# A change to a kernel

A Trainium2 kernel in raw Bass. Each change is traced through the code before it is run; then its result is given, and at the end why.

## The inputs

From the reference program:

~~~python
D_MODEL = 1024
BATCH = 1
SEQ = 1024
DEPTH = 2
CTX_LEN = 256
GRID_W = 64
WIN_HEADS = 8
WIN_KV_HEADS = 2
WIN_GROUP = WIN_HEADS // WIN_KV_HEADS
WIN_HEAD_DIM = 64
WINDOW = 128
BAND_BLOCK = 128
MLA_HEADS = 8
MLA_Q_RANK = 384
MLA_KV_RANK = 256
MLA_NOPE_DIM = 64
MLA_ROPE_DIM = 32
MLA_V_DIM = 64
QUERY_BLOCK = 128
N_EXPERTS = 16
CAPACITY_FACTOR = 2
EXPERT_FF = 1024
ROPE_THETA = 10000.0
LN_EPS = 1e-5
RMS_EPS = 1e-6
NEG_INF = -1e30
ALPHA = (2 * DEPTH) ** 0.25
BETA = (8 * DEPTH) ** -0.25
N_BRANCH = 2
WIN_Q_W = WIN_HEADS * WIN_HEAD_DIM
WIN_KV_W = WIN_KV_HEADS * WIN_HEAD_DIM
MLA_OUT_W = MLA_HEADS * MLA_V_DIM
WIN_SCALE = WIN_HEAD_DIM ** -0.5
MLA_SCALE = (MLA_NOPE_DIM + MLA_ROPE_DIM) ** -0.5
KEY_SIZES = [WIN_KV_W, WIN_KV_W, MLA_KV_RANK, MLA_ROPE_DIM]
QUERY_SIZES = [WIN_Q_W, MLA_Q_RANK, N_BRANCH * D_MODEL]
KEY_COLS = sum(KEY_SIZES)
IN_COLS = KEY_COLS + sum(QUERY_SIZES)
kernel_name = "hybrid_dit_gqa_mla_ecmoe"
_drawn_inputs = setup_inputs
def setup_inputs(seed: int = 0) -> dict:
    key = jax.random.key(seed)
    ks = jax.random.split(key, 24)
    f32 = jnp.float32
    L, D = DEPTH, D_MODEL
    def nrm(k, shape, scale):
        return jax.random.normal(k, shape, f32) * scale
    def gain(k, shape):
        return 1.0 + 0.02 * jax.random.normal(k, shape, f32)
    return {
        "x": nrm(ks[0], (BATCH, SEQ, D), 1.0),
        "c": nrm(ks[1], (BATCH, D), 1.0),
        "ctx": nrm(ks[2], (BATCH, CTX_LEN, D), 1.0),
        "c_ctx": nrm(ks[3], (D,), 1.0),
        "w_ada": nrm(ks[4], (L, D, 6 * D), 0.5 * D ** -0.5),
        "b_ada": nrm(ks[5], (L, 6 * D), 0.02),
        "w_in": nrm(ks[6], (L, D, IN_COLS), D ** -0.5),
        "attn_sink": nrm(ks[7], (L, WIN_HEADS), 0.5),
        "mla_q_norm": gain(ks[8], (L, MLA_Q_RANK)),
        "mla_kv_norm": gain(ks[9], (L, MLA_KV_RANK)),
        "w_uq": nrm(ks[10], (L, MLA_Q_RANK, MLA_HEADS * (MLA_NOPE_DIM + MLA_ROPE_DIM)), MLA_Q_RANK ** -0.5),
        "w_ukv": nrm(ks[11], (L, MLA_KV_RANK, MLA_HEADS * (MLA_NOPE_DIM + MLA_V_DIM)), MLA_KV_RANK ** -0.5),
        "w_oa": nrm(ks[12], (L, WIN_Q_W, D), WIN_Q_W ** -0.5),
        "w_ob": nrm(ks[13], (L, MLA_OUT_W, D), MLA_OUT_W ** -0.5),
        "w_out": nrm(ks[14], (L, D, D), BETA * D ** -0.5),
        "ln1_g": gain(ks[15], (L, D)),
        "ln1_b": nrm(ks[16], (L, D), 0.02),
        "w_router": nrm(ks[17], (L, D, N_EXPERTS), D ** -0.5),
        "w_exp_gate": nrm(ks[18], (L, N_EXPERTS, D, EXPERT_FF), D ** -0.5),
        "w_exp_up": nrm(ks[19], (L, N_EXPERTS, D, EXPERT_FF), D ** -0.5),
        "w_exp_down": nrm(ks[20], (L, N_EXPERTS, EXPERT_FF, D), BETA * EXPERT_FF ** -0.5),
        "ln2_g": gain(ks[21], (L, D)),
        "ln2_b": nrm(ks[22], (L, D), 0.02),
    }
def setup_inputs(seed=0):
    import zlib
    import numpy as np
    out = dict(_drawn_inputs(seed))
    spreads = {}
    factors = {'ctx': 8.0,
     'c_ctx': 4.205,
     'b_ada': 8.0,
     'attn_sink': 64.0,
     'mla_q_norm': 8.0,
     'mla_kv_norm': 8.0,
     'w_uq': 8.0,
     'w_oa': 2.807,
     'w_ob': 2.815}
    for name, (base, spread) in spreads.items():
        noise = np.random.default_rng([zlib.crc32(name.encode()), seed]).standard_normal(out[name].shape)
        drawn = base * np.exp(spread * noise) if base else spread * noise
        out[name] = __import__('jax').numpy.asarray(drawn.astype(out[name].dtype))
    for name, factor in factors.items():
        out[name] = (out[name] * factor).astype(out[name].dtype)
    return out
~~~

## The kernel

This version passes the check below. Parts that the changes do not touch are left out, as marked.

~~~python
from contextlib import ExitStack
import concourse.bass as bass
import numpy as np
from concourse import mybir
F32 = mybir.dt.float32
U32 = mybir.dt.uint32
ALU = mybir.AluOpType
ACT = mybir.ActivationFunctionType
AX = mybir.AxisListType
P = 128
D = 1024
KD = D // P
CTX, SEQ = 256, 1024
TOK = CTX + SEQ
TC, TT = CTX // P, TOK // P
# ... lines 16 to 18 left out
MH, NOPE, ROPE, MV = 8, 64, 32, 64
QR, KVR = 384, 256
MQ = NOPE + ROPE
# ... lines 22 to 24 left out
LN_EPS, RMS_EPS, NEG = 1e-5, 1e-6, -1e30
ALPHA = float((2 * DEPTH) ** 0.25)
WSCALE = float(WD ** -0.5)
MSCALE = float(MQ ** -0.5)
C_KA, C_CKV, C_KR, C_QA, C_CQ, C_G = 0, 256, 512, 544, 1056, 1440
NPJ = C_G
def ds(i, n):
    return slice(i, i + n) if isinstance(i, int) else bass.ds(i, n)
class Sems:
    def __init__(self, sems, before=None):
        self.sems, self.before = sems, before or {}
    def __getitem__(self, name):
        return self.sems[name]
    def __call__(self, name, n):
# ... lines 39 to 45 stand in the diff
    n |= {k: TT for k in "h_a h_d p1 p2 p0 rms rstd norm latT latc_a latc_d used_d ropeW kr kn qro tW qW_cp ka_cp".split()}
    n |= {k: 2 * TT for k in "xT ukv uq tK tQ kT_cp qM_cp".split()}
    n |= {k: 16 * pairs for k in "sM sW mxM mxW pM pW".split()}
    n |= {k: KD * chunks for k in "g sg mrg".split()}
    n |= {k: 16 * tiles for k in "xr_in x1_st z_st".split()}
    n |= {k: tiles for k in "es tot y y_mid y_used lnv lnr lnb lnn x1 h2a h2d zs z_set rt rt_cp st2 sq2 rs2 n2 g2".split()}
    n |= {k: 2 * tiles for k in "osb fT fcp x1T mst".split()}
    n |= {k: 1 for k in "sm_m sm_e aff affT topk sel sel_cp".split()}
    n |= {k: E for k in "stage_g stage_s xa xd".split()}
    n |= {k: 16 * E * g for k in "gat sc".split()}
    n |= {k: 8 * E for k in "au sil act yt".split()}
    n |= {k: 4 * E for k in "yc_a yc_d".split()}
    n |= {k: 2 * E for k in "xgT bk ylat".split()}
    n["yctx"] = 2 * E * ctx
    return n
def build(nc, a, out):
    with ExitStack() as ctx:
# ... lines 63 to 66 left out
        qM_d = dram("q_latent_attn", (TT, MQ, MH * P))
        qW_d = dram("q_window", (TT, P, 4 * P))
# ... lines 69 to 73 left out
        PS = ctx.enter_context(nc.psum_tensor("PS", [P, 8, 512], F32))
# ... lines 75 to 90 left out
        R = 512
# ... lines 92 to 99 left out
        w_uq = at(R + 11520, 3, MH * MQ)
# ... lines 101 to 107 left out
        ksb = at(R + 20480, MH, MQ)
        qsb = at(R + 21248, MH, MQ)
# ... lines 110 to 116 left out
        V = at(O + 10240, TT, MH * MV)
        kaZ = at(O + 15360, WKV, TOK + P)
        va = at(O + 18176, TT + 1, WKV * WD)
        tabs = at(O + 25728, TT, 192)
# ... lines 121 to 126 left out
        qMt = at(R + 15360, 2, MH, P)
        qWt = at(R + 17408, 2, 4, P)
        mask = at(R + 18432, 2, 640)
        osb = at(R + 19712, 2, 512)
# ... lines 131 to 145 left out
        logit = at(O + 22656, TT, E)
        afft = at(O + 22816, TT, E)
# ... lines 148 to 171 left out
        TL = [list(range(TT)), list(range(TC, TT))]
        NT = [len(t) for t in TL]
        NPAIR = [n // 2 for n in NT]
# ... lines 175 to 180 left out
        counts = layer_counts(TT, NCH[0], 32 + 4 * 80, 1)
        own = sems(counts)
        L = [Sems(own), Sems(own, counts)]
        block = ctx.enter_context(nc.Block())
        def x_rows(l, t):
            if l:
                return xs_d[ds(t * P, P), :]
            if isinstance(t, int) and t < TC:
                return a["ctx"][0, t * P:(t + 1) * P, :]
            return a["x"][0, ds((t - TC) * P, P), :]
        def tiles(eng, body, first=0):
            for t in range(first, TC):
                body(t, t, False)
            with eng.Fori(TC, TT - 1) as t:
                body(t, t, False)
            body(TT - 1, TT - 1, True)
        def kind(t):
            return 1 if isinstance(t, int) and t < TC else 0
        def mod_bc(l, v, part):
# ... lines 200 to 212 stand in the diff
                body(0, 0, None, 0)
            with eng.Fori(0, 3) as i:
                body(i + 1 - l, TC + i * 2, i, i + 1)
            body(4 - l, TC + 6, 3, None)
        HEADS = [(j // 8, j % 8) for j in range(16)] + [(0, 0)]
        def nchunks(k, full):
            return (3, 2)[k] if full else 1
        def chunk_count(j, k, full):
            return j * (nchunks(0, full) + nchunks(1, full)) + k * nchunks(0, full)
        def chunks_before(l, p, lp):
            if lp is None:
                return 0
            return p * 80 if l else (p - 1) * 80 + 32
        def peeled(eng, n, body):
            body(0)
            with eng.Fori(1, n) as i:
                body(i)
        def with_first(eng, body):
            body(0, False)
            body(1, False)
            with eng.Fori(2, E - 1) as e:
                body(e, False)
            body(E - 1, True)
        @block.sync
        def _(sp):
            def ld(dst, src, sem):
                sp.dma_start(dst, src).then_inc(sem, 16)
# ... lines 240 to 260 left out
            def ada_chunk(l, i):
                for u in range(2):
                    j = l * 12 + i * 2 + u
                    if not isinstance(j, int) or j >= 2:
                        sp.wait_ge(G["ada"], j - 1)
                    cols = ds((i * 2 + u) * 512, 512)
                    ld(adaw[l][:, u], a["w_ada"][l].rearrange("(k p) n -> p k n", p=P)[:, :, cols], G[f"ada_in{u}"])
                    ld(adab[l][0:1, u, :], a["b_ada"][l:l + 1, cols], G[f"ada_in{u}"])
            def ada_weights(l):
                w = proj_weights(0)
                for i in range(6):
                    ada_chunk(l, i)
                    for dst, src in w[i * len(w) // 6:(i + 1) * len(w) // 6]:
                        ld(dst, src, L[0]["wp_in"])
                ld(xb, x_rows(0, 0), L[0]["x_in"])
            def ada_rows(l):
                sp.wait_ge(G["mod_st0"], 16 * 6 * (l + 1))
                sp.wait_ge(G["mod_st1"], 16 * 6 * (l + 1))
                ld(mrow[0:96, l, :], mod_d[l], G["modr_in"])
            ada_weights(0)
            for l in range(DEPTH):
                s = L[l]
                if l:
                    sp.wait_ge(*L[l - 1]("au", 8 * E))
                    for dst, src in proj_weights(l):
                        ld(dst, src, s["wp_in"])
                    sp.wait_ge(*L[l - 1]("sc", 32 * E))
                ld(tabs, a["rope"].rearrange("(t p) n -> p t n", p=P), s["wp_in"])
# ... lines 289 to 291 left out
                def keep_x(t):
                    sp.wait_ge(*L[0]("g2", t + 1))
                    ld(xs_d[ds(t * P, P), :], xb, L[0]["out_st"])
                if l:
                    keep_x(0)
                def step(t, n, last):
                    sp.wait_ge(*s("h_a", t + 1))
                    sp.wait_ge(*s("h_d", t + 1))
                    ld(hT_d[:, :, ds(t * P, P)], hts, s["h_st"])
                    if not last and l == 0:
                        sp.wait_ge(*s("xT", 2 * t + 2))
                        ld(xb, x_rows(l, t + 1), s["x_in"])
                    if not last and l:
                        keep_x(t + 1)
                    sp.wait_ge(*s("qW_cp", t + 1))
                    ld(qW_d[ds(t, 1)].rearrange("o p n -> (o p) n"), qWs.rearrange("p a b -> p (a b)"), s["qW_st"])
# ... lines 308 to 317 stand in the diff
                        if not (isinstance(p, int) and p == 0):
# ... lines 319 to 332 stand in the diff
                        f = i * 2 + u
                        if not isinstance(i, int):
                            sp.wait_ge(*s("g", (f - 1) * NCH[l]))
                        wg = w[:, :, C_G:C_G + 2 * D].rearrange("p k (g n) -> p k g n", g=2)
                        ld(mwt[:, u, 0:8, :], wg[:, :, 0, ds(f * P, P)], s[f"mw_in{u}"])
                        ld(mwt[:, u, 8:16, :], wg[:, :, 1, ds(f * P, P)], s[f"mw_in{u}"])
                        ld(mwt[:, u, 16:20, :], a["w_oa"][l].rearrange("(k p) n -> p k n", p=P)[:, :, ds(f * P, P)], s[f"mw_in{u}"])
                        ld(mwt[:, u, 20:24, :], a["w_ob"][l].rearrange("(k p) n -> p k n", p=P)[:, :, ds(f * P, P)], s[f"mw_in{u}"])
                weights(0)
                sp.wait_ge(*s("pv", 32 * NPAIR[l]))
                for ci, (c0, cn) in enumerate(CH[l]):
                    ld(hTr[:, :, c0:c0 + cn], hT_d[:, :, c0:c0 + cn], s[f"hT_in{ci}"])
                with sp.Fori(1, 4) as i:
                    weights(i)
                ld(w_o, a["w_out"][l].rearrange("(k p) n -> p k n", p=P), s["wo_in"])
                def ring_load(e, c):
# ... lines 349 to 352 left out
                    v = src[ds(e, 1)].rearrange("o (k p) n -> p (o k) n", p=P)
                    ld(ring[:, c], v[:, :, blk * 256:(blk + 1) * 256], s[f"ring{c // 2 if c < 8 else c - 4}"])
                sp.wait_ge(*s("mrg", 8 * NCH[l]))
                ld(gb1[:, 0, :], a["ln1_g"][l:l + 1, :].to_broadcast([P, D]), s["lnc_in"])
                ld(gb1[:, 1, :], a["ln1_b"][l:l + 1, :].to_broadcast([P, D]), s["lnc_in"])
                for v in range(2):
                    ld(m2b[:, v, :], mod_bc(l, v, 2), s["lnc_in"])
                ld(wrt, a["w_router"][l].rearrange("(k p) e -> p k e", p=P), s["lnc_in"])
                for v in range(2):
                    ld(m5b[:, v, :], mod_bc(l, v, 5), s["m5_in"])
                ld(xr, x_rows(l, TL[l][0]), s["xr_in"])
                def step1(t, n, last):
                    n = t - TL[l][0]
                    if not last:
                        sp.wait_ge(*s("zs", n + 1))
                        ld(xr, x_rows(l, t + 1), s["xr_in"])
                    sp.wait_ge(*s("x1", n + 1))
                    ld(x1_d[ds(t * P, P), :], x1t, s["x1_st"])
                    sp.wait_ge(*s("z_set", n + 1))
                    ld(z_d[ds(t * P, P), :], zs, s["z_st"])
# ... lines 373 to 377 left out
                tiles(sp, step1, TL[l][0])
                if l == 0:
                    with sp.Fori(1, 6) as i:
                        ada_chunk(1, i)
                    ada_rows(1)
                    sp.wait_ge(G["ada"], 24)
                sp.wait_ge(*s("y", NT[l]))
                for c in range(ahead, RING):
                    ring_load(0, c)
                def experts(e):
                    for c in range(RING):
                        if c < 8:
                            sp.wait_ge(*s("au", (e - 1) * 8 + (c // 2) * 2 + 2))
                        else:
                            sp.wait_ge(*s("yt", (e - 1) * 8 + (c - 8) * 2 + 2))
                        ring_load(e, c)
                with sp.Fori(1, E) as e:
                    experts(e)
        @block.tensor
        def _(pe):
# ... lines 398 to 402 left out
            def tr(o, i):
                return pe.transpose(o, i, ident)
# ... lines 405 to 408 left out
            def ada_products(l, between=None):
# ... lines 410 to 418 left out
                with pe.Fori(1, 4) as i:
# ... lines 420 to 422 left out
                with pe.Fori(4, 6) as i:
# ... lines 424 to 427 left out
            for l in range(DEPTH):
                s = L[l]
                def x_transposes(t):
                    if l:
                        pe.wait_ge(*L[0]("g2", t + 1))
                    else:
                        pe.wait_ge(*s("x_in", (t + 1) * 16))
                    for c in range(2):
                        for k in range(4):
                            m = tr(PS[:, 4 + c, k * P:(k + 1) * P], xb[:, (c * 4 + k) * P:(c * 4 + k + 1) * P])
# ... lines 438 to 441 left out
                pe.wait_ge(*s("wp_in", 16 * 14))
                def step(t, n, last):
# ... lines 444 to 450 left out
                    kv_only = l == DEPTH - 1 and isinstance(t, int) and t < TC
# ... lines 452 to 462 left out
                    for k in range(2):
                        tr(PS[:, 7, k * P:(k + 1) * P], latn[:, k * P:(k + 1) * P])
                    for k in range(1 if kv_only else 3):
                        m = tr(PS[:, 3, k * P:(k + 1) * P], latn[:, KVR + k * P:KVR + (k + 1) * P])
# ... lines 467 to 476 left out
                    for h in range(2):
                        n = MQ if kv_only else 384
                        mms(PS[:, 3 + h, 0:n], [(latTt[:, 2 + k, :], w_uq[:, k, h * 384:h * 384 + n]) for k in range(1 if kv_only else 3)]).then_inc(s["uq"], 1)
                    pe.wait_ge(*s("ropeW", t + 1))
                    for k in range(4):
                        tr(PS[:, 7, k * P:(k + 1) * P], rW[:, 2 * k:2 * k + 2, :])
                    tr(PS[:, 1, 0:P], rW[:, 8:10, :]).then_inc(s["tW"], 1)
                    pe.wait_ge(*s("kr", t + 1))
                    pe.wait_ge(*s("kn", t + 1))
                    for g in (1, 0):
                        for h in range(4):
                            m = tr(PS[0:MQ, 5 + g, h * P:(h + 1) * P], ksb[:, g * 4 + h, :])
                        m.then_inc(s["tK"], 1)
                    pe.wait_ge(*s("qro", t + 1))
                    for g in range(2):
                        for h in range(4):
                            m = tr(PS[0:MQ, 3 + g, h * P:(h + 1) * P], qsb[:, g * 4 + h, :])
                        m.then_inc(s["tQ"], 1)
                tiles(pe, step)
                pe.wait_ge(*s("kT_cp", 2 * TT))
                pe.wait_ge(*s("qM_cp", 2 * TT))
                pe.wait_ge(*s("qW_cp", TT))
                pe.wait_ge(*s("ka_cp", TT))
                pe.wait_ge(*s("used_d", TT))
                def scores(p, lp, j, k):
                    u, h = HEADS[j]
                    full = lp is not None
# ... lines 504 to 510 stand in the diff
                    if k == 0:
                        nk = TOK if full else CTX
                        for b, c0 in enumerate(range(0, nk, 512)):
                            cn = min(512, nk - c0)
                            parts.append([(PS[:, b, 0:cn], kT[0:MQ, h, c0:c0 + cn])])
                        q = qMt[0:MQ, u, h, :]
                    else:
                        q = qWt[:, u, h % 4, :]
                        kz = kaZ[:, h // 4, :]
                        parts.append([(PS[:, 3, 0:CTX], kz[:, 0:CTX])])
                        if full:
                            parts[0].append((PS[:, 3, CTX:512], kz[:, ds((lp * 2 + u + 1) * P, 2 * P)]))
                            parts.append([(PS[:, 4, 0:P], kz[:, ds((lp * 2 + u + 3) * P, P)])])
                    def part(i):
                        if i == 0:
                            first()
                        for o, keys in parts[i]:
                            m = pe.matmul(o, q, keys, start=True, stop=True)
                        if i == len(parts) - 1:
                            m.then_inc(s["sW" if k else "sM"], 1)
                    return [lambda i=i: part(i) for i in range(len(parts))]
                def lead(p, lp):
                    for k in range(2):
                        for f in scores(p, lp, 0, k):
                            f()
                def pair(p, t0, lp, lp_next):
                    full = lp is not None
                    ch0 = chunks_before(l, p, lp)
                    start = isinstance(p, int) and p == 0
# ... lines 540 to 545 stand in the diff
                            pe.wait_ge(*s("pt", cc))
                        for kt in range(c * 4, min(c * 4 + 4, nkt)):
                            m = tr(PS[:, 5, (kt - c * 4) * P:(kt - c * 4 + 1) * P], (PM, PW)[k][:, kt * P:(kt + 1) * P])
                        m.then_inc(s["tr"], 1)
                    def outputs(j, k):
                        u, h = HEADS[j]
                        nkt = ((10, 5)[k]) if full else 2
                        pe.wait_ge(*s("pt", ch0 + chunk_count(j, k, full) + nchunks(k, full)))
                        if h == 0 and not (start and u == 0):
                            pe.wait_ge(*s("osb", (p * 2 + u) * 2))
                        if k == 0:
                            vs = [V[:, kt, h * MV:(h + 1) * MV] for kt in range(nkt)]
                        else:
                            g = h // 4
                            vs = [va[:, kt, g * WD:(g + 1) * WD] for kt in range(2)]
# ... lines 561 to 576 stand in the diff
                                nxt = scores(p, lp, j + 1, k)
                            else:
                                nxt = scores(p, lp_next, 16, k) if lp_next is not None else []
                            for c in range(max(nchunks(k, full), len(nxt))):
                                if c < nchunks(k, full):
                                    transposes(j, k, c)
# ... lines 583 to 591 stand in the diff
                    for ci, (c0, cn) in enumerate(CH[l]):
                        q = f * NCH[l] + ci
                        set_ = (u * NCH[l] + ci) % 2 * 4
                        if not isinstance(q, int) or q >= 2:
                            pe.wait_ge(*s("mrg", q - 1))
                        if ci == 0:
                            pe.wait_ge(*s(f"mw_in{u}", (i + 1) * 64))
                        if isinstance(q, int) and q < 2:
                            todo = [(0, *CH[l][0]), (4, *CH[l][1])] if q == 0 else []
                        else:
                            todo = [(set_, c0, cn)]
                        for b0, d0, dn in todo:
                            mms(PS[:, b0, 0:dn], [(mwt[:, u, 16 + k, :], oaT[:, k, d0:d0 + dn]) for k in range(4)])
                            mms(PS[:, b0 + 1, 0:dn], [(mwt[:, u, 20 + k, :], obT[:, k, d0:d0 + dn]) for k in range(4)])
                        pe.wait_ge(*s(f"hT_in{ci}", 16))
                        mms(PS[:, set_ + 2, 0:cn], [(mwt[:, u, k, :], hTr[:, k, c0:c0 + cn]) for k in range(KD)])
                        mms(PS[:, set_ + 3, 0:cn], [(mwt[:, u, 8 + k, :], hTr[:, k, c0:c0 + cn]) for k in range(KD)]).then_inc(s["g"], 1)
                for u in range(2):
                    merge_block(0, u)
                with pe.Fori(1, 4) as i:
                    for u in range(2):
# ... lines 613 to 619 stand in the diff
                    if c == 0 and not (isinstance(n, int) and n == 0):
                        pe.wait_ge(*s("y_used", n))
                    for k in range(c * 4, c * 4 + 4):
                        for h in range(2):
                            m = pe.matmul(PS[:, h, :], mst[:, k, :], w_o[:, k, h * 512:(h + 1) * 512], start=k == 0, stop=k == KD - 1)
                    m.then_inc(s["y" if c else "y_mid"], 1)
                def x1_transposes(t):
                    n = t - TL[l][0]
                    pe.wait_ge(*s("x1", n + 1))
                    if not (isinstance(n, int) and n == 0):
                        pe.wait_ge(*s("h2a", n))
                        pe.wait_ge(*s("h2d", n))
                    for c in range(2):
                        for k in range(4):
                            m = tr(PS[:, 2 + c, k * P:(k + 1) * P], x1t[:, (c * 4 + k) * P:(c * 4 + k + 1) * P])
# ... lines 635 to 640 stand in the diff
                        pe.wait_ge(*s("rt_cp", n))
                    mms(PS[:, 4, 0:E], [(h2t[:, k, :], wrt[:, k, :]) for k in range(KD)]).then_inc(s["rt"], 1)
                def y_step(t):
                    y_half(t, 0)
                    if not isinstance(t, int) or t - TL[l][0] >= 2:
                        router(t - 2)
                    y_half(t, 1)
                    if not isinstance(t, int) or t - TL[l][0] >= 1:
                        x1_transposes(t - 1)
                for t in range(TL[l][0], TC + 2):
                    y_step(t)
                with pe.Fori(TC + 2, TT) as t:
                    y_step(t)
                router(TT - 2)
                x1_transposes(TT - 1)
                router(TT - 1)
                pe.wait_ge(*s("aff", 1))
                for i, t in enumerate(TL[l]):
# ... lines 659 to 675 left out
                def xg_transposes(e):
# ... lines 677 to 680 left out
                    for c in range(2):
                        for k in range(4):
                            m = tr(PS[:, c, k * P:(k + 1) * P], xg[:, (c * 4 + k) * P:(c * 4 + k + 1) * P])
# ... lines 684 to 689 left out
                def back(e):
                    pe.wait_ge(*s("yc_a", e * 4 + 4))
                    pe.wait_ge(*s("yc_d", e * 4 + 4))
                    for r in range(2):
                        for j in range(4):
                            m = tr(PS[:, (7, 0)[r], j * P:(j + 1) * P], yT[:, r * 4 + j, 0:P])
# ... lines 696 to 736 left out
        def _(act):
# ... lines 738 to 752 left out
            for l in range(DEPTH):
                s = L[l]
                def h_half(t, sem_val=None):
                    v = kind(t)
                    act.wait_ge(*s("xT", 2 * t + 1))
                    if not (isinstance(t, int) and t == 0):
                        act.wait_ge(*s("h_st", 16 * t))
# ... lines 760 to 764 left out
                def norm_x(t):
                    q = L[0]
# ... lines 767 to 775 left out
                def step(t, n, last):
# ... lines 777 to 797 left out
                    for i, g in enumerate((1, 0)):
# ... lines 799 to 802 left out
                        A(V[:, ds(t, 1), g * 256:(g + 1) * 256].rearrange("p o (h c) -> p (o h) c", h=4), src[:, :, NOPE:], ACT.Copy)
# ... lines 804 to 809 left out
                    for i, g in enumerate((1, 0)):
                        act.wait_ge(*s("tK", 2 * t + i + 1))
                        A(kT[0:MQ, g * 4:(g + 1) * 4, ds(t * P, P)], PS[0:MQ, 5 + g, :].rearrange("p (h c) -> p h c", h=4), ACT.Copy).then_inc(s["kT_cp"], 1)
                tiles(act, step)
                def pair(p, t0, lp, lp_next, leading=False):
                    full = lp is not None
                    ch0 = chunks_before(l, p, lp)
                    start = isinstance(p, int) and p == 0
                    def expo(j, k):
                        u, h = HEADS[j]
                        wide = full or j == 16
                        act.wait_ge(*s("mxW" if k else "mxM", p * 16 + j + 1))
                        if k == 0:
                            nk = TOK if wide else CTX
                            if j or not start:
                                act.wait_ge(*s("tr", ch0 + (chunk_count(j - 1, 1, full) if j else 0)))
# ... lines 826 to 831 left out
                    def copy_chunk(j, k, c):
                        nkt = ((10, 5)[k]) if full else 2
                        a0, a1 = c * 4, min(c * 4 + 4, nkt)
                        act.wait_ge(*s("tr", ch0 + chunk_count(j, k, full) + c + 1))
                        A((PTM, PTW)[k][:, a0:a1, :].rearrange("p a b -> p (a b)"), PS[:, 5, 0:(a1 - a0) * P], ACT.Copy).then_inc(s["pt"], 1)
                    def turn(u):
                        for kk in range(2):
                            act.wait_ge(*s("fT", (p * 2 + u) * 2 + kk + 1))
                            A((obT, oaT)[kk][:, :, ds((t0 + u) * P, P)], PS[:, 5, :].rearrange("p (a b) -> p a b", a=4), ACT.Copy).then_inc(s["fcp"], 1)
# ... lines 841 to 844 left out
                    for j in range(16):
                        copy_chunk(j, 0, 0)
                        if full:
                            copy_chunk(j, 0, 2)
                        copy_chunk(j, 1, 0)
                        if full:
# ... lines 851 to 857 left out
                        if j in (8, 15):
                            turn(j // 15)
                led_pairs(act, l, lambda p, lp: pair(p, 0, lp, None, True), pair)
# ... lines 861 to 871 left out
                with act.Fori(1, 4) as i:
                    for u in range(2):
                        merge_block(i * 2 + u, u)
                def ln_a(t):
                    n = t - TL[l][0]
# ... lines 877 to 884 left out
                def tr_a(t):
                    n = t - TL[l][0]
# ... lines 887 to 894 left out
                def logits_a(t):
                    act.wait_ge(*s("rt", t - TL[l][0] + 1))
                    A(logit[:, ds(t, 1), :].rearrange("p o e -> p (o e)"), PS[:, 4, 0:E], ACT.Copy).then_inc(s["rt_cp"], 1)
                def step_a(t):
                    if not isinstance(t, int) or t - TL[l][0] >= 2:
                        logits_a(t - 2)
                    if not isinstance(t, int) or t - TL[l][0] >= 1:
                        tr_a(t - 1)
                    ln_a(t)
                for t in range(TL[l][0], TC + 2):
                    step_a(t)
                with act.Fori(TC + 2, TT) as t:
                    step_a(t)
                logits_a(TT - 2)
                tr_a(TT - 1)
                logits_a(TT - 1)
                tl = TL[l][0]
                act.wait_ge(*s("sm_m", 1))
                A(afft[:, tl:TT, :], afft[:, tl:TT, :], ACT.Exp).then_inc(s["sm_e"], 1)
# ... lines 914 to 947 left out
                def norm_pair(i):
                    for u in range(2):
# ... lines 950 to 953 left out
                        if u == 0 and not isinstance(i, int):
                            act.wait_ge(*s("out_st", i * 32))
                        A(o2[:, u, :], z2[:, u, :], ACT.Identity, scale=stat[:, 12 + 2 * u:13 + 2 * u], bias=stat[:, 13 + 2 * u:14 + 2 * u]).then_inc(s["n2"], 1)
                    for u in range(2):
                        n = i * 2 + u
                        act.wait_ge(*s("g2", n + 1))
                        act.dma_start(out[0, ds(n * P, P), :], o2[:, u, :]).then_inc(s["out_st"], 16)
                peeled(act, NPAIR[l], norm_pair)
            act.wait_ge(*L[DEPTH - 1]("out_st", 16 * NT[DEPTH - 1]))
        @block.vector
        def _(dve):
# ... lines 965 to 994 left out
            for l in range(DEPTH):
                s = L[l]
                if l:
                    dve.wait_ge(*L[l - 1]("sc", 16 * E * 2))
                def zeros():
                    dve.memset(kaZ.rearrange("p a b -> p (a b)"), 0.0)
                    dve.memset(va[:, TT, :], 0.0)
                    dve.drain()
                def h_half(t):
                    v = kind(t)
                    dve.wait_ge(*s("xT", 2 * t + 2))
                    if not (isinstance(t, int) and t == 0):
                        dve.wait_ge(*s("h_st", 16 * t))
# ... lines 1008 to 1012 left out
                def norm_x(t):
                    q = L[0]
                    dve.wait_ge(*q("z_in0", (t + 1) * 16))
                    for h in range(2):
                        dve.bn_stats(stat[:, 32 + 6 * h:38 + 6 * h], z2[:, 0, h * 512:(h + 1) * 512])
                    dve.drain()
                    dve.bn_aggr(stat[:, 26:28], stat[:, 32:44]).then_inc(q["st2"], 1)
                    dve.wait_ge(*q("sq2", t + 1))
                    dve.reciprocal(stat[:, 12:13], stat[:, 24:25])
                    dve.drain()
                    dve.tensor_scalar(stat[:, 13:14], stat[:, 26:27], stat[:, 12:13], -1.0, ALU.mult, ALU.mult).then_inc(q["rs2"], 1)
                    dve.wait_ge(*q("n2", t + 1))
                    TTR(o2[:, 0, :], o2[:, 0, :], gb2[:, 0, :], ALU.mult)
                    dve.drain()
                    if not (isinstance(t, int) and t == 0):
                        dve.wait_ge(*s("xT", 2 * t))
# ... lines 1029 to 1037 stand in the diff
                    tab = tabs[:, ds(t, 1), :].rearrange("p o n -> p (o n)")
                    if l and not last:
                        norm_x(t + 1)
                    dve.wait_ge(*s("rms", t + 1))
                    dve.reciprocal(stat[:, 4:6], stat[:, 2:4]).then_inc(s["rstd"], 1)
                    dve.wait_ge(*s("latT", t + 1))
                    for k in range(3):
                        m = dve.tensor_scalar(latTt[:, 2 + k, :], PS[:, 3, k * P:(k + 1) * P], gcol[:, l, 2 + k:3 + k], None, ALU.mult)
                    m.then_inc(s["latc_d"], 1)
                    if not last:
                        h_half(t + 1)
                    dve.wait_ge(*s("p0", t + 1))
                    if not (isinstance(t, int) and t == 0):
                        dve.wait_ge(*s("tW", t))
                    dve.tensor_copy(va[:, ds(t, 1), :].rearrange("p o n -> p (o n)"), PS[:, 1, P:2 * P])
# ... lines 1053 to 1069 left out
                    for g in range(2):
                        m = dve.tensor_copy(kaZ[g * 64:(g + 1) * 64, g, ds(t * P, P)], PS[g * 64:(g + 1) * 64, 1, 0:P])
# ... lines 1072 to 1074 left out
                    for g in range(2):
                        dve.wait_ge(*s("tQ", 2 * t + g + 1))
                        dve.tensor_copy(qMs[0:MQ, g * 4:(g + 1) * 4, :].rearrange("p a b -> p (a b)"), PS[0:MQ, 3 + g, :]).then_inc(s["qM_cp"], 1)
                tiles(dve, step)
                dve.wait_ge(*s("m_in", 32))
                def pair(p, t0, lp, lp_next, leading=False):
                    full = lp is not None
                    ch0 = chunks_before(l, p, lp)
                    start = isinstance(p, int) and p == 0
                    def stats(j, k):
                        u, h = HEADS[j]
                        wide = full or j == 16
                        if k == 0:
                            nk = TOK if wide else CTX
                            dve.wait_ge(*s("sM", p * 16 + j + 1))
                            dve.tensor_reduce(stat[:, 31:32], PS[:, 0:3, :].rearrange("p b n -> p (b n)")[:, 0:nk], AX.X, ALU.max, negate=True)
                            dve.drain()
                            dve.tensor_scalar(stat[:, 32 + u * 8 + h:33 + u * 8 + h], stat[:, 31:32], MSCALE, None, ALU.mult).then_inc(s["mxM"], 1)
                        else:
# ... lines 1094 to 1100 stand in the diff
                            dve.tensor_tensor_reduce(out=PW[:, 0:nk], in0=PS[:, 3:5, :].rearrange("p b n -> p (b n)")[:, 0:nk],
                                                     in1=mask[:, u, 0:nk], scale=WSCALE, scalar=-3.0e38,
                                                     op0=ALU.add, op1=ALU.max, accum_out=stat[:, 30:31])
                            dve.drain()
                            dve.tensor_scalar(stat[:, 48 + u * 8 + h:49 + u * 8 + h], stat[:, 30:31], -1.0, sinks[:, l, 1, h:h + 1],
                                              ALU.mult, ALU.min).then_inc(s["mxW"], 1)
                    def copy_chunk(j):
                        dve.wait_ge(*s("tr", ch0 + chunk_count(j, 0, full) + 2))
                        dve.tensor_copy(PTM[:, 4:8, :].rearrange("p a b -> p (a b)"), PS[:, 5, :]).then_inc(s["pt"], 1)
                    def finish(u):
                        dve.wait_ge(*s("pW", p * 16 + 8 * u + 8))
                        TTR(stat[:, 8:16], stat[:, 48 + u * 8:56 + u * 8], sinks[:, l, 0, :], ALU.add).then_inc(s["es"], 1)
                        dve.wait_ge(*s("tot", p * 2 + u + 1))
                        TTR(stat[:, 80 + u * 8:88 + u * 8], stat[:, 80 + u * 8:88 + u * 8], stat[:, 16:24], ALU.add)
# ... lines 1115 to 1118 left out
                        dve.wait_ge(*s("pv", p * 32 + 16 * u + 16))
                        if u or not start:
                            dve.wait_ge(*s("fT", (p * 2 + u) * 2))
                        for kk, c in ((0, 64), (1, 80)):
                            r = stat[:, c + u * 8:c + 8 + u * 8].unsqueeze(2).to_broadcast([P, 8, 64])
                            TTR(osb[:, kk, :].rearrange("p (h d) -> p h d", h=8), PS[:, 6 + kk, :].rearrange("p (h d) -> p h d", h=8), r, ALU.mult).then_inc(s["osb"], 1)
# ... lines 1125 to 1128 left out
                    for j in range(16):
                        if full:
# ... lines 1131 to 1136 left out
                led_pairs(dve, l, lambda p, lp: pair(p, 0, lp, None, True), pair)
                def merge_block(f, u):
                    for ci, (c0, cn) in enumerate(CH[l]):
# ... lines 1140 to 1145 left out
                        TTR(mrgT[:, ds(f, 1), c0:c0 + cn].rearrange("p o n -> p (o n)"), sg[:, set_, 0, 0:cn], sg[:, set_, 1, 0:cn], ALU.add).then_inc(s["mrg"], 1)
                for u in range(2):
                    merge_block(u, u)
                with dve.Fori(1, 4) as i:
                    for u in range(2):
                        merge_block(i * 2 + u, u)
                dve.wait_ge(*s("lnc_in", 16 * 5))
                def ln_d(t):
                    n = t - TL[l][0]
# ... lines 1155 to 1179 left out
                def tr_d(t):
                    n = t - TL[l][0]
# ... lines 1182 to 1189 left out
                for t in range(TL[l][0], TC + 2):
                    ln_d(t)
                with dve.Fori(TC + 2, TT) as t:
                    ln_d(t)
                tr_d(TT - 1)
                tl = TL[l][0]
                nt = NT[l]
                dve.wait_ge(*s("rt_cp", nt))
                lg = logit[:, tl:TT, :]
                av = afft[:, tl:TT, :]
# ... lines 1200 to 1239 left out
                def stage(e, j, sem):
                    m = dve.tensor_copy(icur[:, j:j + 1], idxT[:, 0, ds(e, 1)])
                    if l == 0:
                        m = dve.tensor_copy(icur[0:CAP_C, j + 1:j + 2], idxT[0:CAP_C, 1, ds(e, 1)])
# ... lines 1244 to 1252 left out
                def rows_out(e):
# ... lines 1254 to 1256 left out
                    for r in range(2):
# ... lines 1258 to 1261 left out
                        dve.scalar_tensor_tensor(out=Y[:, r * 512:(r + 1) * 512], in0=PS[:, ((7, 0), (5, 6))[l][r], :], scalar=affS[:, 0, ds(e, 1)],
                                                 in1=m5b[:, 0, r * 512:(r + 1) * 512], op0=ALU.mult, op1=ALU.mult).then_inc(s["ylat"], 1)
                        if l == 0:
                            dve.scalar_tensor_tensor(out=Yc[0:CAP_C, r * 512:(r + 1) * 512], in0=PS[0:CAP_C, 1 + r, :],
                                                     scalar=affS[0:CAP_C, 1, ds(e, 1)], in1=m5b[0:CAP_C, 1, r * 512:(r + 1) * 512],
# ... lines 1267 to 1296 left out
                with dve.Fori(0, NPAIR[l]) as i:
# ... lines 1298 to 1316 left out
        def _(pool):
            def ada_stores(l, i0, i1):
                with pool.Fori(i0, i1) as i:
                    for u in range(2):
                        pool.wait_ge(G["rowc"], l * 12 + i * 2 + u + 1)
                        dst = mod_d[l].rearrange("(v k) p -> v (k p)", v=2)[:, ds((i * 2 + u) * 512, 512)]
                        pool.dma_start(dst, adar[0:2, u, :]).then_inc(G[f"mod_st{u}"], 16)
            ada_stores(0, 0, 6)
            for l in range(DEPTH):
                s = L[l]
                pool.wait_ge(*s("mrg", 8 * NCH[l]))
                tl = TL[l][0]
                def take(t):
                    n = t - tl
                    for c in range(2):
                        if not (isinstance(n, int) and n == 0):
                            pool.wait_ge(*s("y" if c else "y_mid", n))
                        pool.tensor_copy(mst[:, c * 4:c * 4 + 4, :], mrgT[:, c * 4:c * 4 + 4, ds(t * P, P)]).then_inc(s["mst"], 1)
                take(tl)
                with pool.Fori(tl + 1, TT) as t:
# ... lines 1337 to 1379 left out
                if l == 0:
                    pool.dma_start(z2[:, 0, :], z_d[0:P, :]).then_inc(s["z_in0"], 16)
                    with pool.Fori(1, TT) as t:
                        pool.wait_ge(*s("n2", t))
                        pool.dma_start(z2[:, 0, :], z_d[ds(t * P, P), :]).then_inc(s["z_in0"], 16)
                else:
                    for u in range(2):
                        pool.dma_start(z2[:, u, :], z_d[(tl + u) * P:(tl + u + 1) * P, :]).then_inc(s[f"z_in{u}"], 16)
                    with pool.Fori(0, NPAIR[l] - 1) as i:
                        for u in range(2):
                            pool.wait_ge(*s("n2", i * 2 + u + 1))
                            pool.dma_start(z2[:, u, :], z_d[ds((i * 2 + u + 2 + tl) * P, P), :]).then_inc(s[f"z_in{u}"], 16)
_INS = ["x", "c", "ctx", "c_ctx", "w_ada", "b_ada", "w_in", "attn_sink", "mla_q_norm", "mla_kv_norm", "w_uq", "w_ukv",
        "w_oa", "w_ob", "w_out", "ln1_g", "ln1_b", "w_router", "w_exp_gate", "w_exp_up", "w_exp_down", "ln2_g", "ln2_b"]
def _tables():
# ... lines 1395 to 1405 left out
    still = np.concatenate([np.ones((CTX, WD)), np.zeros((CTX, WD)), np.ones((CTX, ROPE)), np.zeros((CTX, ROPE))], 1)
# ... lines 1407 to 1411 left out
    z = np.zeros((P, P))
    mask = np.concatenate([z, z, prev, z, nxt], 1).astype(np.float32)
    full = np.full((P, P), off)
    edge = np.stack([np.stack([full, prev, prev, prev]), np.stack([nxt, nxt, nxt, full])]).astype(np.float32)
    return {"ident": np.eye(P, dtype=np.float32), "rope": rope, "wmask": mask, "edge": edge}
# ... lines 1417 to 1432 left out
~~~

## The check

Each version is built for the chip and then run in the instruction-level simulator with its race detector on. The run must end, and the outputs must be finite and agree with the reference within bounds. A version can fail by a data race, a semaphore race, a deadlock, NaN or inf, wrong values, a read of memory that it has not written, or a refusal by the build. The simulator fills memory that was never written with NaN and refuses most reads of bytes that still belong to an earlier tile.

## Change 1, to the kernel above

~~~diff
--- before.py
+++ after.py
@@ -39,7 +39,7 @@
         return self.sems[name], n + self.before.get(name, 0)
 def layer_counts(tiles, chunks, tr, ctx):
     pairs, g = tiles // 2, 1 + ctx
-    n = dict(wp_in=14 * 16, q_in0=pairs * 48, q_in1=pairs * 48, m_in=32, tr=tr, pt=tr, pv=pairs * 32, hT_in0=16, hT_in1=16, hT_in2=16, mw_in0=KD * 32, mw_in1=KD * 32,
+    n = dict(wp_in=14 * 16, q_in0=pairs * 32, q_in1=pairs * 32, mk_in0=pairs * 16, mk_in1=pairs * 16, m_in=32, tr=tr, pt=tr, pv=pairs * 32, hT_in0=16, hT_in1=16, hT_in2=16, mw_in0=KD * 32, mw_in1=KD * 32,
              wo_in=16, lnc_in=5 * 16, m5_in=32, z_in0=16 * tiles, z_in1=0, gb2_in=32, out_st=16 * tiles)
     n |= {f"ring{i}": 16 * E * (2 if i < 4 else 1) for i in range(8)}
     n |= {k: 16 * TT for k in "x_in h_st qW_st qM_st".split()}
@@ -200,13 +200,9 @@
             r = (v * 6 + part) * KD
             return mod_d[l, r:r + KD, :].rearrange("(o k) p -> o (k p)", o=1).to_broadcast([P, D])
         def pairs(eng, l, body):
-            if l == 0:
-                body(0, 0, None)
-                with eng.Fori(0, 4) as i:
-                    body(i + 1, TC + i * 2, i)
-            else:
-                with eng.Fori(0, 4) as i:
-                    body(i, TC + i * 2, i)
+            body(0, 0 if l == 0 else TC, None if l == 0 else 0)
+            with eng.Fori(l, 4) as i:
+                body(i + 1 - l, TC + i * 2, i)
         def led_pairs(eng, l, lead, body):
             lead(0, None if l == 0 else 0)
             if l == 0:
@@ -308,10 +304,18 @@
                     sp.wait_ge(*s("qM_cp", 2 * t + 2))
                     ld(qM_d[ds(t, 1)].rearrange("o p n -> (o p) n"), qMs[0:MQ].rearrange("p a b -> p (a b)"), s["qM_st"])
                 tiles(sp, step)
+                def q_tile(t0, u):
+                    ld(qMt[0:MQ, u].rearrange("p a b -> p (a b)"), qM_d[ds(t0 + u, 1)].rearrange("o p n -> (o p) n"), s[f"q_in{u}"])
+                    ld(qWt[:, u].rearrange("p a b -> p (a b)"), qW_d[ds(t0 + u, 1)].rearrange("o p n -> (o p) n"), s[f"q_in{u}"])
+                sp.wait_ge(*s("h_st", 16 * TT))
+                if l:
+                    sp.wait_ge(*L[0]("out_st", 16 * TT))
+                for u in range(2):
+                    q_tile(TL[l][0], u)
+                for u in range(2):
+                    ld(mask[:, u, :], a["wmask"], s["m_in"])
                 sp.wait_ge(*s("qM_st", 16 * TT))
                 sp.wait_ge(*s("qW_st", 16 * TT))
-                for u in range(2):
-                    ld(mask[:, u, :], a["wmask"], s["m_in"])
                 sp.wait_ge(*s("m_in", 32))
                 def pair(p, t0, lp):
                     for u in range(2):
@@ -319,14 +323,13 @@
                             sp.wait_ge(*s("sM", p * 16 - 8 + 8 * u))
                             sp.wait_ge(*s("sW", p * 16 - 8 + 8 * u))
                             sp.wait_ge(*s("mxW", p * 16 - 8 + 8 * u))
-                        ld(qMt[0:MQ, u].rearrange("p a b -> p (a b)"), qM_d[ds(t0 + u, 1)].rearrange("o p n -> (o p) n"), s[f"q_in{u}"])
-                        ld(qWt[:, u].rearrange("p a b -> p (a b)"), qW_d[ds(t0 + u, 1)].rearrange("o p n -> (o p) n"), s[f"q_in{u}"])
+                            q_tile(t0, u)
                         if lp is None:
-                            ld(mask[:, u, 256:384], a["edge"][0, 0], s[f"q_in{u}"])
+                            ld(mask[:, u, 256:384], a["edge"][0, 0], s[f"mk_in{u}"])
                         elif u == 0:
-                            ld(mask[:, 0, 256:384], a["edge"][0, ds(lp, 1)].rearrange("o p n -> (o p) n"), s[f"q_in{u}"])
+                            ld(mask[:, 0, 256:384], a["edge"][0, ds(lp, 1)].rearrange("o p n -> (o p) n"), s[f"mk_in{u}"])
                         else:
-                            ld(mask[:, 1, 512:640], a["edge"][1, ds(lp, 1)].rearrange("o p n -> (o p) n"), s[f"q_in{u}"])
+                            ld(mask[:, 1, 512:640], a["edge"][1, ds(lp, 1)].rearrange("o p n -> (o p) n"), s[f"mk_in{u}"])
                 pairs(sp, l, pair)
                 def weights(i):
                     for u in range(2):
@@ -504,7 +507,7 @@
                     cnt = p * 16 + j
                     def first():
                         if h == 0 and k == 0:
-                            pe.wait_ge(*s(f"q_in{u}", (p + j // 16) * 48 + 48))
+                            pe.wait_ge(*s(f"q_in{u}", (p + j // 16) * 32 + 32))
                         if j or not (isinstance(p, int) and p == 0):
                             pe.wait_ge(*s("mxW" if k else "pM", cnt))
                     parts = []
@@ -540,6 +543,10 @@
                     def transposes(j, k, c):
                         nkt = ((10, 5)[k]) if full else 2
                         cc = ch0 + chunk_count(j, k, full) + c
+                        if j == 9 and k == 0 and c == 0:
+                            pe.wait_ge(*s("fcp", p * 4 + 2))
+                        if j == 0 and k == 0 and c == 0 and not start:
+                            pe.wait_ge(*s("fcp", p * 4))
                         if c == 0:
                             pe.wait_ge(*s("pW" if k else "pM", p * 16 + j + 1))
                         if not (isinstance(cc, int) and cc == 0):
@@ -561,16 +568,14 @@
                             if full:
                                 vs += [va[:, ds(lp * 2 + u + 1 + i, 1), g * WD:(g + 1) * WD].rearrange("p o d -> p (o d)") for i in range(3)]
                         mms(PS[:, 6 + k, h * 64:(h + 1) * 64], [((PTM, PTW)[k][:, kt, :], vs[kt]) for kt in range(nkt)]).then_inc(s["pv"], 1)
-                    def turn(u, j):
-                        for kk in range(2):
-                            pe.wait_ge(*s("osb", (p * 2 + u) * 2 + kk + 1))
-                            pe.wait_ge(*s("pt", ch0 + chunk_count(j + 1, 0, full)))
-                            if kk or u or not start:
-                                pe.wait_ge(*s("fcp", (p * 2 + u) * 2 + kk))
-                            for i in range(4):
-                                m = tr(PS[:, 5, i * P:(i + 1) * P], osb[:, kk, i * P:(i + 1) * P])
-                            m.then_inc(s["fT"], 1)
-                        pe.wait_ge(*s("fcp", (p * 2 + u) * 2 + 2))
+                    def turn(u, j, kk):
+                        pe.wait_ge(*s("osb", (p * 2 + u) * 2 + kk + 1))
+                        pe.wait_ge(*s("pt", ch0 + chunk_count(j + 1, 0, full)))
+                        if kk or u or not start:
+                            pe.wait_ge(*s("fcp", (p * 2 + u) * 2 + kk))
+                        for i in range(4):
+                            m = tr(PS[:, 5, i * P:(i + 1) * P], osb[:, kk, i * P:(i + 1) * P])
+                        m.then_inc(s["fT"], 1)
                     for j in range(16):
                         for k in range(2):
                             if j < 15:
@@ -583,9 +588,14 @@
                                 if c < len(nxt):
                                     nxt[c]()
                         outputs(j, 0)
+                        if j == 8:
+                            turn(0, j, 0)
                         outputs(j, 1)
-                        if j in (8, 15):
-                            turn(j // 15, j)
+                        if j == 8:
+                            turn(0, j, 1)
+                        if j == 15:
+                            turn(1, j, 0)
+                            turn(1, j, 1)
                 led_pairs(pe, l, lead, pair)
                 def merge_block(i, u):
                     f = i * 2 + u
@@ -613,7 +623,6 @@
                         merge_block(i, u)
                 pe.wait_ge(*s("mrg", 8 * NCH[l]))
                 pe.wait_ge(*s("wo_in", 16))
-                pe.wait_ge(*s("lnc_in", 16 * 5))
                 def y_half(t, c):
                     n = t - TL[l][0]
                     pe.wait_ge(*s("mst", 2 * n + c + 1))
@@ -635,6 +644,8 @@
                         m.then_inc(s["x1T"], 1)
                 def router(t):
                     n = t - TL[l][0]
+                    if isinstance(n, int) and n == 0:
+                        pe.wait_ge(*s("lnc_in", 16 * 5))
                     pe.wait_ge(*s("h2a", n + 1))
                     pe.wait_ge(*s("h2d", n + 1))
                     if not (isinstance(n, int) and n == 0):
@@ -1029,9 +1040,11 @@
                         dve.wait_ge(*q("out_st", 16 * t))
                     TTR(xb, o2[:, 0, :], gb2[:, 1, :], ALU.add).then_inc(q["g2"], 1)
                 if l:
+                    zeros()
                     dve.wait_ge(*L[0]("gb2_in", 32))
                     norm_x(0)
-                zeros()
+                if l == 0:
+                    zeros()
                 h_half(0)
                 dve.wait_ge(*s("wp_in", 16 * 14))
                 def step(t, n, last):
@@ -1094,7 +1107,7 @@
                             nk = 640 if wide else CTX
                             dve.wait_ge(*s("sW", p * 16 + j + 1))
                             if h == 0:
-                                dve.wait_ge(*s(f"q_in{u}", (p + j // 16) * 48 + 48))
+                                dve.wait_ge(*s(f"mk_in{u}", (p + j // 16) * 16 + 16))
                             if j or not start:
                                 dve.wait_ge(*s("tr", ch0 + chunk_count(j, 0, full)))
                             dve.nop(nofuse=True)
~~~

### Trace

1. Hunks in order.
- `layer_counts`: `q_in0/1` drop to `pairs*32`; new `mk_in0/1` of `pairs*16`.
- `pairs`: the first body call is peeled for both layers.
- SP: `q_tile` is added; the first two q tiles and both `wmask` loads now precede the `qM_st`/`qW_st` waits; waits on `h_st` and, for layer 1, `L[0] out_st` are added. Edge loads move to `mk_in`.
- PE `scores`: the `q_in` value becomes 32 per pair.
- PE `transposes`: `fcp` waits at j == 9 and at j == 0 (not start).
- PE `turn(u, j, kk)`: split in two, and the trailing `fcp` wait is removed. Bank 5, `osb`, `fT`, `fcp`.
- PE: the `lnc_in` wait moves into `router`.
- DVE: `zeros()` moves earlier in layer 1.
- DVE `stats`: waits on `mk_in`.

2. Counts. Layer 0 has 5 pairs. `q_tile` runs for p = 0 ahead of the loop and for p = 1..4 inside it, two DMAs of 16 each, so `q_in0` ends at 160 = 5*32. `mk_in0` gets one DMA per pair, 80 = 5*16. Layer 1 has 4 pairs: 128 and 64, above the bases 160 and 80. PE waits `(p + j//16)*32 + 32`: 32 at p = 0, 64 for the lead of p = 1, 160 for the lead of p = 4. DVE waits 16, 32, ..., 80. All match. The names in the printed `layer_counts` come to roughly 120, under the 256 semaphores on the core, of which some are reserved.

3. `pairs`. Layer 0: `body(0, 0, None)`, then i = 0..3 gives p = 1..4 and t0 = 2, 4, 6, 8. Layer 1: `body(0, 2, 0)`, then i = 1..3 gives p = 1..3 and t0 = 4, 6, 8. The integer `lp = 0` goes through `ds(0, 1)`, a slice, so the edge view keeps its shape. At p == 0 the reuse waits and `q_tile` are skipped, and the early call used `TL[l][0]` = 0 or 2, the same tiles.

4. Is the early read of `qM_d`/`qW_d` ordered after its stores? Tiles 0 and 1, or 2 and 3, are read. SP has waited `qM_cp` at 2*TT in the last `step`. That fill of the single `qMs` buffer has to follow completion of earlier stores, which would make stores 0..8 land first. The `qM_st` and `qW_st` waits of the copying engines are in left-out lines, so this closes only as far as the single staging buffers imply it. Whether `qMs` or `qWs` shares bytes with `qMt`, `qWt` or `mask` is also in left-out lines. The new `h_st` and `out_st` waits cover the stores that read `hts` and `xb`.

5. Edge against `wmask`: `sp.wait_ge(*s("m_in", 32))` still stands ahead of `pair`. For p = 1, u = 0 the edge reload waits `mxW` at 8, by which time DVE has passed `mk_in0` at 16 and read the mask. For u = 1 the value is 16. The Trainium skill's page on DMA warns that two DMAs in flight on one semaphore can fill each other's count; here the wait asks for the full sum of both q DMAs, and the next pair's DMAs are issued only after `sM` shows that the first sum was met.

6. `turn` at j = 8. `outputs(8, 0)` has h == 0, u == 1 and waits `osb` at `(p*2+1)*2`, so both `osb` halves of u = 0 exist. `turn(0, 8, 0)` waits `pt` up to `chunk_count(9, 0)`; all transposes of j = 8 were issued before it, so ACT can reach that count. It writes bank 5. `outputs(8, 1)` writes bank 7 and `turn(0, 8, 1)` waits `fcp` at p*4+1. ACT's `turn(0)` copies in that order. No cycle appears.

7. Who replaces the removed `pe.wait_ge(*s("fcp", (p * 2 + u) * 2 + 2))`? For u = 0 the value was p*4+2. The next bank 5 write is `transposes(9, 0, 0)`, which now waits exactly that, and it precedes `nxt[0]()`. For u = 1 the value was p*4+4. The next pair's `transposes(0, 0, 0)` waits `fcp` at p*4 with the new p: at p = 1 that is 4. Good for pairs 1..4. The lead scores write banks 0 to 4 only.

8. What follows the last pair? In layer 0, p = 4, `turn(1, 15, 1)` waits `fcp` at 19, transposes `osb` into bank 5 and increments `fT` to 20. No further `transposes` comes, so nothing on PE waits for `fcp` = 20. Next in the queue is `merge_block(0, 0)`, q = 0: the `mrg` wait is skipped because q < 2, then `pe.wait_ge(*s("mw_in0", 64))`. Its `todo` is `[(0, *CH[l][0]), (4, *CH[l][1])]`, and for b0 = 4 the second `mms` writes `PS[:, b0 + 1, 0:dn]`, bank 5.

9. Does another wait order that write after ACT's last read of bank 5, `A((obT, oaT)[kk]..., PS[:, 5, :]...)` with kk = 1? `mw_in0` comes from SP's `weights(0)`, issued after `pairs`, whose waits are `sM`, `sW` and `mxW`: none depends on the last `turn` of ACT. SP's `pv` wait comes after `weights(0)` and PE increments `pv` itself. `hT_in0` is waited only after those `mms`, and does not depend on `fcp` either. The printed hunk runs directly from `led_pairs(pe, l, lead, pair)` into `merge_block`, and `led_pairs` as printed adds no wait. PE's write of bank 5 and ACT's read of it are therefore unordered. The Trainium skill's PSUM page makes two engines on one bank and quadrant at once a collision.

10. The data has the same hole. The last ACT copy writes `oaT` for tile 9. In layer 1, with tokens 256..1279 in what the `todo` list suggests are two chunks, the second chunk contains tile 9, and `mms(PS[:, b0, 0:dn], ... oaT[:, k, d0:d0+dn])` reads it with only `fcp` p*4+3 known. That is a second unordered pair, in SBUF. `obT` is covered by that kk = 0 count.

11. Router in layer 1. Python tiles are t = 2, 3; the first router call is inside `Fori(4, TT)`, where n is not an int, so the `lnc_in` wait is never emitted. Is `wrt` read unordered? DVE does `dve.wait_ge(*s("lnc_in", 16 * 5))` before `ln_d`, `x1` follows it, and PE waits `x1` in `x1_transposes` before any router. The read is ordered. Layer 0 emits the wait at router(0).

12. `zeros()` earlier in layer 1 touches `kaZ` and `va`. DVE has passed `sc` = 512 of layer 0. `norm_x` is used for later tiles after the old `zeros()` position too, so its buffers cannot share those bytes. It ends with a drain.

13. Weighing. The missing last `fcp` wait is present on every schedule as an unordered pair, first in layer 0 at bank 5, then again in layer 1 with `oaT`. The layout questions of step 4 are only possible. In real timing ACT may finish before PE reaches bank 5, so values could come out right, but the race detector judges order. The forecast is a data race between the merge's matmul into bank 5 and ACT's final copy out of it.

Verdict before the run: it fails with a data race (chance of passing: 5 in 100).

### Result

The version failed with a data race.

~~~text
PsumBankConflict: PSUM bank conflict (core 0): PE WRITE(PS) and the earlier Activation READ(PS) both use PSUM bank 5, partitions 0-31, and nothing orders them: the earlier instruction is Activation instruction #682 and engine PE is only synchronized with Activation instructions through #681.
Prior Instruction I-9832 : ACT Activation wait:S[fT]>=20 out=[dt.float32@arena_set+1664:[[53200, 128], [1280, 4], [1, 128]]] in=[dt.float32@PS_set+2560:[[4096, 128], [1, 512]], 0, 1, 0] func=ActivationFunctionType.Copy  update:S[fcp]++1
Current Instruction I-3565 :  PE Matmult out=[dt.float32@PS_set+2560:[[4096, 128], [1, 512]]] in=[dt.float32@arena_set+5888:[[53200, 128], [1, 512]], dt.float32@arena_set+48128:[[53200, 128], [1, 128]]] start_tensor_calc=True stop_tensor_calc=False tile_size=(128, 128) tile_position=(0, 0) 
~~~

## Trying a fix

Steps 8 and 9 found it: PE's write at `PS_set+2560` is bank 5 in `merge_block`, ACT's `fT` >= 20 copy is #682, and PE is synchronized only through #681. A repair can supply `fcp` = 20, or 16 in layer 1; one wait after `led_pairs` also covers step 10.

~~~diff
--- before.py
+++ after.py
@@ -598,4 +598,5 @@
                             turn(1, j, 1)
                 led_pairs(pe, l, lead, pair)
+                pe.wait_ge(*s("fcp", 4 * NPAIR[l]))
                 def merge_block(i, u):
                     f = i * 2 + u
~~~

The wait asks 20 in layer 0 and 16 above the base in layer 1, the totals that `layer_counts` gives `fcp`. ACT's last copy needs only `fT`, which PE raises before this wait, so no cycle arises. Bank 5, `oaT` and `obT` are then ordered before the merge. What remains is a fault later in layer 0 or in layer 1, where the early q loads, the moved `zeros()` and the `lnc_in` wait missing from the layer 1 router were not yet exercised. Chance of passing: 88 in 100.

The patched version passed the check.

The run confirms that `fcp` at its total, 20 or 16 above the base, closes the fault and that no other fault shows in either layer; the patched version was not run on a chip. Of the two totals, the printed call of `layer_counts` gives only the 20; the 16 is four copies for each of layer 1's four pairs. The patch cures the race. It gives up starting the merge's first matmuls, into banks 0 and 1, during ACT's last copy. A wait just before the b0 = 4 entry could serve too, if unprinted `CH` keeps the last tile out of chunk 0.

## Why change 1 failed

The deciding rule is the PSUM page's: on one bank and quadrant the chip does not arbitrate between two engines; it raises an error, and reads can return wrong data. Before the change, the wait at the end of `turn` held PE after every pair, the last included. A chip run of the failing version is exposed, though twelve matmuls (banks 0, 1 and 4) precede the write and may hide it; not run.

The trace in hindsight. The forecast was right, and by the true cause. Steps 8 and 9 decided it, and they hold. The recounts hold too: 120 names, 19 and 20, p*4+3.

Step 4 rested on left-out waits and layout. Step 11 rested on a left-out `x1` increment, step 10 on the unprinted `CH`, and step 12 on inference about addresses. Step 6 names ACT alone for `pt`; in full pairs DVE's `copy_chunk` raises it too, and the transposes it needs are issued before the wait as well. No run reported step 10's second fault, the unordered `oaT` read, because the failing run stopped in layer 0; the wait after `led_pairs` orders that read in any case. That version's pass also settles, for the checker, what steps 4, 11 and 12 left open; it says nothing about the chip.

To carry over. When a trailing wait is moved to the next user of what it guards, a PSUM bank or a buffer, list every next user, including the phase after the last loop trip, and check that each is ordered after the last conflicting access before it, by the moved wait or by another.
